# A change to a kernel

A Trainium2 kernel in raw Bass. Each change is traced through the code before it is run; then its result is given, and at the end why.

## The inputs

From the reference program:

~~~python
D_MODEL = 1024
BATCH = 1
SEQ = 256
DEPTH = 2
PLE_DIM = 256
N_MIXERS = 2
D_FF = 2816
FFN_HALF = 0.5
MLA_HEADS = 16
MLA_Q_RANK = 512
MLA_KV_RANK = 256
MLA_NOPE = 64
MLA_ROPE = 32
MLA_V = 64
ROPE_THETA = 10000.0
FOX_HEADS = 16
FOX_HEAD_DIM = 64
Q_BLOCK = 128
EPS = 1e-6
N_MLA_LAYERS = (DEPTH + N_MIXERS - 1) // N_MIXERS
N_FOX_LAYERS = DEPTH // N_MIXERS
DEPTH_2 = 1
BRANCH_W = D_MODEL // 2
POOL_WINDOWS = (2, 4, 8, 16)
N_POOL_GROUPS = len(POOL_WINDOWS)
POOL_GROUP_W = BRANCH_W // N_POOL_GROUPS
DILATED_GROUPS = ((128, 1), (512, 4), (2048, 16))
N_ATT_GROUPS = len(DILATED_GROUPS)
HEAD_DIM = 64
HEADS_PER_GROUP = BRANCH_W // HEAD_DIM
N_ATT_HEADS = N_ATT_GROUPS * HEADS_PER_GROUP
QKV_W = N_ATT_HEADS * HEAD_DIM
NUM_BUCKETS = 32
MAX_DISTANCE = 1024
IN_W = 2 * BRANCH_W + 3 * QKV_W + BRANCH_W + 2 * D_MODEL
RMS_EPS = 1e-6
NEG_INF = -1e30
_drawn_inputs = setup_inputs
def setup_inputs(seed=0):
    out = dict(first_inputs(seed))
    for name, value in second_inputs(seed + 1).items():
        if name != "x":
            out[name + "_2"] = value
    return out
def setup_inputs(seed=0):
    import zlib
    import numpy as np
    out = dict(_drawn_inputs(seed))
    spreads = {}
    factors = {'mla_g_q_lat': 3.292,
     'mla_g_qn': 3.404,
     'mla_g_kn': 3.43,
     'fox_g_qn': 3.068,
     'fox_g_kn': 2.706,
     'norm_gain_2': 3.971,
     'b_gate_2': 28.701,
     'rel_bias_2': 4.641,
     'pool_scale_2': 3.137}
    for name, (base, spread) in spreads.items():
        noise = np.random.default_rng([zlib.crc32(name.encode()), seed]).standard_normal(out[name].shape)
        drawn = base * np.exp(spread * noise) if base else spread * noise
        out[name] = __import__('jax').numpy.asarray(drawn.astype(out[name].dtype))
    for name, factor in factors.items():
        out[name] = (out[name] * factor).astype(out[name].dtype)
    return out
~~~

## The kernel

This version passes the check below. Parts that the changes do not touch are left out, as marked.

~~~python
from contextlib import ExitStack
import numpy as np
import concourse.bass as bass
from concourse import mybir
F32 = mybir.dt.float32
F32R = mybir.dt.float32r
BF16 = mybir.dt.bfloat16
I32 = mybir.dt.int32
ALU = mybir.AluOpType
ACT = mybir.ActivationFunctionType
AX = mybir.AxisListType.X
P = 128
S = 256
NT = S // P
D = 1024
DK = D // P
# ... lines 17 to 28 left out
RING = 4
GC = 2048
# ... lines 31 to 77 left out
    before = {"mla": (1, 1, 1, 0), "fox": (0, 0, 0, 1), "b2": (0, 0, 0, 0)}
# ... lines 79 to 89 left out
def build(nc, I, out):
    with ExitStack() as ctx:
        def sem(name):
            return ctx.enter_context(nc.semaphore(name))
# ... lines 94 to 101 left out
        wh = sb("wh", [P, RING, GC], F32R)
        wl = sb("wl", [P, RING, GC], F32R)
        h = sb("h", [P, NT, D])
        hn = sb("hn", [P, NT, D])
        x_at = top[0]
        xh = sb("xh", [P, DK, S], F32R)
        xl = sb("xl", [P, DK, S], F32R)
# ... lines 109 to 134 left out
            def x(name, shape, dt=F32, offset=None):
                n = int(np.prod(shape[1:])) * (2 if dt == BF16 else 4)
                o = at[0] if offset is None else offset
                at[0] = max(at[0], o + (n + 31) // 32 * 32)
                return nc.alloc_sbuf_tensor_at(name, list(shape), dt, offset=XB + o)
            return x
        x = region()
        ah = x("ah", [P, 2 * FCH, S], F32R)
        al = x("al", [P, 2 * FCH, S], F32R)
        sg = x("sg", [P, 2, NT, 256])
        a_n = x("a_n", [P, 2, NT, 256])
# ... lines 146 to 152 stand in the diff
        qn = x("qn", [P, NT, H * DQ])
        kn = x("kn", [P, NT, H * DQ])
        vn = x("vn", [P, NT, H * HD])
        lat = x("lat", [P, NT, QR + KVR])
        o_l = NT * (H * DQ * 2 + H * HD + QR + KVR) * 4
        lh = x("lh", [P, 6, S], F32R)
        ll = x("ll", [P, 6, S], F32R)
        qkT = x("qkT", [P, 2, 2 * S], offset=o_l)
# ... lines 161 to 184 left out
        zh = x("zh", [P, DK, S], F32R)
        zl = x("zl", [P, DK, S], F32R)
        gts = x("gts", [P, NT, 2 * D])
        o_g = (2 * 3 * NT * 512 + 2 * DK * S) * 4
# ... lines 189 to 204 left out
        mg = x("mg", [P, NT, D])
        fg = x("fg", [P, D])
# ... lines 207 to 215 left out
        acc_t = ctx.enter_context(nc.psum_tensor("acc", [P, NT, 2, 512], F32))
# ... lines 217 to 220 left out
        h_d = nc.dram_tensor("h_by_token", (S, D), F32, kind="Internal")
        def acc(q, t):
            return acc_t[:, t, q % 2, :]
# ... lines 224 to 230 left out
        raw_in = [sem(f"raw_in{i}") for i in range(RING)]
        piece_in = [sem(f"piece_in{i}") for i in range(DK)]
        piece_hi = sem("piece_hi")
        piece_lo = sem("piece_lo")
        warm_set = sem("warm_set")
        hi_done = sem("hi_done")
        lo_done = sem("lo_done")
        w_used = sem("w_used")
        acc_ready = sem("acc_ready")
# ... lines 240 to 245 stand in the diff
        xh_done = sem("xh_done")
        silu_done = sem("silu_done")
        ah_done = sem("ah_done")
        gate_done = sem("gate_done")
        lat_sq = sem("lat_sq")
        lat_rstd = sem("lat_rstd")
        lh_done = sem("lh_done")
        heads_sq = sem("heads_sq")
# ... lines 254 to 284 left out
        def acc_reads(q):
            return 2 * (q // 2) + 2
        def tile_ready(eng, q, t, g, i=0, di=0):
            if t == 0 or g is None:
                eng.wait_ge(acc_ready, q + 1 + di * i)
            else:
                eng.wait_ge(w_used, g + 1 + 2 * di * i)
# ... lines 292 to 310 left out
        def _(sp):
            def room(g, i=0):
                if g >= RING + 2:
                    sp.wait_ge(lo_done, g - RING - 1 + RING * i)
                elif g >= RING:
                    sp.wait_ge(piece_lo, 4 * (g - RING + 1))
            def fetch(g, parts, i=0):
                room(g, i)
                for dst, src in parts:
                    sp.dma_start(dst, src).then_inc(raw_in[g % RING], 16)
# ... lines 321 to 324 left out
            def wide(g, w, row, col=0):
                dst = raw[:, g % RING, :].rearrange("p (k n) -> p k n", k=2)
                src = w[row:row + 256, col:col + D].rearrange("(k p) n -> p k n", p=P)
                fetch(g, [(dst[:, j:j + 1, :], src[:, j:j + 1, :]) for j in range(2)])
            def gate_up(g, w, k, c, i=0):
                dst = raw[:, g % RING, :].rearrange("p (k u n) -> p k u n", k=4, u=2)
                fetch(g, [(dst[:, :, j, :], w[512 * k:512 * k + 512, bass.ds(c * 256 + j * FF, 256)]
                           .rearrange("(k p) n -> p k n", p=P)) for j in range(2)], i)
            def ffn(name, w_in, w_out):
# ... lines 334 to 350 left out
                for c in range(FCH):
                    wide(g0 + 2 * FCH + c, w_out, 256 * c)
            def load_x(t):
                sp.dma_start(h[:, t, :], I["x"][0, t * P:(t + 1) * P, :]).then_inc(x_in[t], 16)
            load_x(0)
            ffn("f0", I["ffn1_w_in"][0], I["ffn1_w_out"][0])
            g = PLAN["mla"][0]
            for k in range(2):
                tall(g + k, I["mla_w_in"][0], 512 * k, QR, LAT - QR)
            for k in range(2):
                tall(g + 2 + k, I["mla_w_in"][0], 512 * k, 0)
            for c in range(2):
                wide(g + 4 + c, I["mla_w_ukv"][0], 0, D * c)
            for c in range(4):
                tall(g + 6 + c, I["mla_w_uq"][0], 0, 4 * DQ * c, 4 * DQ)
            for k in range(4):
                wide(g + 10 + k, I["mla_w_o"][0], 256 * k)
# ... lines 368 to 376 stand in the diff
            for c in range(6):
                for k in range(2):
                    tall(g + 2 * c + k + (c > 0), I["fox_w_in"][0], 512 * k, 512 * c)
                if c == 0:
                    dst = raw[:, (g + 2) % RING, 0:DK * H].rearrange("p (k n) -> p k n", k=DK)
                    src = I["fox_w_in"][0][:, 3 * D:3 * D + H].rearrange("(k p) n -> p k n", p=P)
                    fetch(g + 2, [(dst[:, 4 * j:4 * j + 4, :], src[:, 4 * j:4 * j + 4, :]) for j in range(2)])
            for k in range(4):
                wide(g + 13 + k, I["fox_w_o"][0], 256 * k)
            ffn("f3", I["ffn2_w_in"][1], I["ffn2_w_out"][1])
            ple("p1", 1)
            g = PLAN["b2"][0]
            for c, (what, j) in enumerate(B2_CHUNKS):
                for k in range(2):
                    tall(g + 2 * c + k, I["w_in_2"][0], 512 * k, B2_COL[what] + 512 * j)
            for n, (w, ks) in enumerate([("w_proj_a_2", 2), ("w_proj_b_2", 2), ("w_out_2", 4)]):
                for k in range(ks):
                    wide(g + 32 + 2 * n + k, I[w][0], 256 * k)
# ... lines 395 to 400 left out
        def rows_ready(eng, r, t):
            if r == 0:
                eng.wait_ge(x_in[t], 16)
            elif r in (4, 8):
                eng.wait_ge(h_added, NT * (r // 4 - 1) + t + 1)
            else:
                q = {1: PLAN["f0"][1] + 12, 2: PLAN["mla"][1] + 11 + H, 3: PLAN["f1"][1] + 12,
                     5: PLAN["f2"][1] + 12, 6: PLAN["fox"][1] + 8 + H, 7: PLAN["f3"][1] + 12,
                     9: PLAN["b2"][1] + B2_OUT + 1}[r]
                eng.wait_ge(acc_read[q % 2], acc_reads(q) - 1 + t)
        def x_cols(x, r, k, t):
            if r == 8:
                x = zh if x is xh else zl
# ... lines 414 to 422 left out
        def _(pe):
# ... lines 424 to 427 left out
            def wait_group(g, i=0):
                pe.wait_ge(lo_done, g - 1 + RING * i)
            def open_acc(q, i=0):
                if q >= 2:
                    pe.wait_ge(acc_read[q % 2], acc_reads(q - 2) + 2 * i)
            def open_tile(q, t):
                if q >= 2:
                    pe.wait_ge(acc_read[q % 2], acc_reads(q - 2) - 1 + t)
# ... lines 436 to 438 left out
            def products(dst, hi, lo, rhs_h, rhs_l, first, last):
                pe.matmul(dst, hi, rhs_h, start=first, stop=False)
                pe.matmul(dst, hi, rhs_l, start=False, stop=False)
                return pe.matmul(dst, lo, rhs_h, start=False, stop=last)
            def tall_group(g, q, ah_, al_, k0, kts, n, first, last, x_wait=None):
                s = g % RING
                for k in range(kts):
                    if x_wait:
                        for t in range(NT):
                            x_wait(t, k0 + k)
                    for t in range(NT):
# ... lines 450 to 453 left out
                        if last and t == 0 and k == kts - 1:
                            mm.then_inc(acc_ready, 1)
                mm.then_inc(w_used, 1)
            def wide_tile(g, q, t, ah_, al_, k0, first, last, between=None, x_wait=None):
                s = g % RING
                for k in range(2):
                    if x_wait:
                        x_wait(t, k0 + k)
# ... lines 462 to 470 left out
                    for n in range(2):
                        r = slice(k * D + n * 512, k * D + (n + 1) * 512)
                        mm = pe.matmul(acc(q + n, t), xb, wh[:, s, r], start=False, stop=en)
                        if en and t == 0:
                            mm.then_inc(acc_ready, 1)
                if t == NT - 1:
                    mm.then_inc(w_used, 1)
            def wide_first(g, q, ah_, al_):
                s = g % RING
                for n in range(2):
                    for t in range(NT):
                        open_tile(q + n, t)
                        for k in range(2):
                            r = slice(k * D + n * 512, k * D + (n + 1) * 512)
                            cols = slice(t * P, (t + 1) * P)
                            mm = products(acc(q + n, t), ah_[:, k, cols], al_[:, k, cols], wh[:, s, r], wl[:, s, r],
                                          k == 0, False)
                mm.then_inc(w_used, 1)
            def wide_stage(g0, q, ah_, al_, kts, k_first=0, x_wait=None, between=None, tiled=False):
                if not tiled:
                    open_acc(q)
                    open_acc(q + 1)
                last = kts // 2 - 1
                for t in range(NT):
                    if tiled:
                        open_tile(q, t)
                        open_tile(q + 1, t)
                    for j in range(last + 1):
                        if t == 0:
                            wait_group(g0 + j)
                        wide_tile(g0 + j, q, t, ah_, al_, k_first + 2 * j, j == 0, j == last,
                                  between if t and j == last else None, x_wait)
            def turn(b, cols, src, rows=P, m=ident):
                return pe.transpose(M[0:rows, b, cols], src, m[:, :])
            def turn_rows(name, t, rows=h, opened=None):
                rd = opened or PLAN[name][3]
                for b in (2 * t, 2 * t + 1):
                    open_m(b, rd[b])
                for k in range(DK):
                    o = (k // 2) * P
                    mm = turn(2 * t + k % 2, slice(o, o + P), rows[:, t, k * P:(k + 1) * P])
                    if k >= DK - 2:
                        mm.then_inc(m_ready[2 * t + k % 2], 1)
            def turn_h(name, r):
                def work():
                    rows_ready(pe, r, 0)
                    turn_rows(name, 0)
                return work
            def x_wait(name):
                rd = PLAN[name][3]
                return lambda t, k: pe.wait_ge(m_read[2 * t + k % 2], rd[2 * t + k % 2] + k // 2 + 1)
            def first_fill(name, r, g, q, n=512):
                ready = x_wait(name)
                for t in range(NT):
                    open_tile(q, t)
                    for k in range(DK):
# ... lines 527 to 538 left out
                        if t == 0 and k == DK - 1:
                            mm.then_inc(acc_ready, 1)
                        if t == NT - 1 and k % 4 == 3:
                            mm.then_inc(w_used, 1)
            def ffn(name, nname, r, after, r_after, with_p=None):
# ... lines 544 to 552 left out
                def turn_products(c, i=0):
                    b, q = c % 2, q0 + c
                    pe.wait_ge(acc_read[q % 2], acc_reads(q) + 2 * i)
# ... lines 556 to 598 left out
            def heads(name, nh, dk, q_of, k_of, v_of, qkT_, pr, pT_, ready):
                base = HEADS[name][1]
                sq = PLAN[name][1] + S_FILL[name]
                def step(i):
# ... lines 603 to 611 left out
                    if 0 <= i - 1 < nh:
# ... lines 613 to 622 left out
                        pe.matmul(sc[:, P:3 * P], identb[:, :], causal[:, :],
                                  start=False, stop=True).then_inc(acc_ready, 1)
                    if 0 <= i - 2 < nh:
                        j = i - 2
                        pe.wait_ge(acc_read[(sq + j) % 2], acc_reads(sq + j))
# ... lines 628 to 656 left out
            def turn_latents(ks, fill):
                pe.wait_ge(acc_read[fill % 2], acc_reads(fill))
                for k in ks:
                    if k % 2 == 0:
                        open_m(k // 2, r[k // 2])
                    for t in range(NT):
                        o = (k % 2) * S + t * P
                        mm = turn(k // 2, slice(o, o + P), lat[:, t, k * P:(k + 1) * P])
# ... lines 665 to 667 left out
            for k in range(2):
                wait_group(g + 2 + k)
                tall_group(g + 2 + k, q + 1, xh, xl, 4 * k, 4, QR, k == 0, k == 1)
                if k == 0:
                    turn_latents(range(4, 6), q)
            for c in range(2):
                wide_stage(g + 4 + c, q + 2 + 2 * c, lh, ll, 2, 4,
# ... lines 675 to 685 left out
            def mla_ready(i):
                if i % 8 == 0:
# ... lines 688 to 690 left out
                    pe.wait_ge(acc_read[fill % 2], acc_reads(fill))
            step = heads("mla", H, DQ, lambda i, t: qn[:, t, i * DQ:(i + 1) * DQ],
                         lambda i, t: kn[:, t, i * DQ:(i + 1) * DQ],
                         lambda i, t: vn[:, t, i * HD:(i + 1) * HD], qkT, probs, pT, mla_ready)
            for i in range(H + 3):
                step(i)
            turn_o("mla")
            wide_stage(g + 10, q + 10 + H, xh, xl, DK, 0, o_wait("mla"), turn_h("n2", 2))
            ffn("f1", "n2", 2, "n3", 3, with_p=0)
# ... lines 700 to 710 stand in the diff
            first_fill("n5", 5, g, q)
            open_acc(q + 1)
            wait_group(g + 2)
            tall_group(g + 2, q + 1, xh, xl, 0, DK, H, True, True)
            for c in range(1, 6):
                open_acc(q + 1 + c)
                for k in range(2):
                    wait_group(g + 1 + 2 * c + k)
                    tall_group(g + 1 + 2 * c + k, q + 1 + c, xh, xl, 4 * k, 4, 512, k == 0, k == 1)
# ... lines 720 to 726 left out
            def fox_ready(i):
                if i == 0:
                    pe.wait_ge(m_read[3], r[3] + 1)
                for c in (0, 2, 4):
                    fill = q + fox_fill(c + i // 8)
                    if i % 8 == 0:
                        pe.wait_ge(acc_read[fill % 2], acc_reads(fill))
# ... lines 734 to 739 left out
            wide_stage(g + 13, q + 7 + H, xh, xl, DK, 0, o_wait("fox"), turn_h("n6", 6))
# ... lines 741 to 745 left out
            def even(i):
                if i < NU:
                    grp, n = UNITS[i]
                    for c in B2_QKV[grp][0:2]:
                        fill = q + B2_FILL[c]
                        pe.wait_ge(acc_read[fill % 2], acc_reads(fill))
# ... lines 752 to 767 left out
            def odd(i):
# ... lines 769 to 781 left out
                if i:
# ... lines 783 to 787 left out
                    pe.wait_ge(acc_read[fill % 2], acc_reads(fill))
# ... lines 789 to 807 left out
            def turn_fill(fill, rows):
# ... lines 809 to 813 left out
                mm.then_inc(acc_ready, 1)
            for c in range(len(B2_CHUNKS)):
                open_acc(q + B2_FILL[c])
                if c == 0:
                    rows_ready(pe, 8, 1)
                    turn_rows("n8", 1)
                    ready = x_wait("n8")
# ... lines 821 to 826 left out
                if c == 10:
# ... lines 828 to 835 left out
                    mm.then_inc(acc_ready, 1)
                if c == 11:
                    fill = q + B2_MIX
                    open_acc(fill)
                    pe.wait_ge(acc_read[(q + B2_POOL) % 2], acc_reads(q + B2_POOL))
# ... lines 841 to 844 left out
                    mm.then_inc(acc_ready, 1)
                if c == 12:
                    pe.wait_ge(acc_read[(q + B2_MIX) % 2], acc_reads(q + B2_MIX))
# ... lines 848 to 851 left out
            wide_stage(g + 32, q + B2_PA, yah, yal, 4, 0,
                       lambda t, k: pe.wait_ge(acc_read[(q + B2_YAT) % 2], acc_reads(q + B2_YAT)) if t + k == 0
# ... lines 854 to 857 left out
            wide_stage(g + 34, q + B2_PB, ybh, ybl, 4, 0,
                       lambda t, k: pe.wait_ge(acc_read[(q + B2_YBT) % 2], acc_reads(q + B2_YBT)) if t + k == 0
# ... lines 860 to 864 left out
            wide_stage(g + 36, q + B2_OUT, zh, zl, DK, 0, merged_wait, None, True)
        @block.scalar
        def _(act):
            act.dma_start(ident[:, :], I["c_mats"][0]).then_inc(ident_in, 16)
            act.dma_start(gains[:, :], I["gains"]).then_inc(gains_in, 16)
# ... lines 870 to 872 left out
            def piece(k):
                w = slice(512 * (k % 4), 512 * (k % 4) + 512)
                act.wait_ge(piece_in[k], 16)
                act.activation(wh[:, k // 4, w], raw[:, k // 4, w], ACT.Copy).then_inc(piece_hi, 1)
            def split(g, i=0):
                s, n = g % RING, columns(g)
                act.wait_ge(raw_in[s], raw_at(g) + 32 * i)
                if g >= RING:
                    act.wait_ge(w_used, g - RING + 1 + RING * i)
# ... lines 882 to 891 left out
            def split_to(n):
                for g in range(done[0], min(n, NGROUPS)):
                    split(g)
                done[0] = max(done[0], min(n, NGROUPS))
# ... lines 896 to 899 left out
            def norm(name, r, before=None, gate=False):
                f, rd = PLAN[name][2:]
                for t in range(NT):
                    for k in range(DK):
                        b = 2 * t + k % 2
                        if r + t == 0 and k != 1:
                            piece(max(k - 1, 0))
                        if k < 2:
                            act.wait_ge(m_ready[b], f[b] + 1)
                        else:
                            act.wait_ge(m_read[b], rd[b] + k // 2)
                        c = NORM_GAIN[r] + k
                        act.activation(x_cols(xh, r, k, t), turned(r, k, t), ACT.Copy,
                                       scale=gains[:, c:c + 1]).then_inc(xh_done, 1)
                    if before and t + 1 < NT:
                        before(t + 1)
                    if not gate:
                        squares(r, t)
                        if t + 1 < NT and r:
                            split_to(done[0] + 1)
            def scaled(r, t):
                act.wait_ge(rstd_done, NT * r + t + 1)
                return rstd[:, t:t + 1]
            def ffn(name, r):
                g0, q0, f0, _ = PLAN[name]
                def silus(c, i=0):
                    q, g = q0 + c, g0 + 2 * c + 1
                    for t in range(NT):
# ... lines 928 to 930 left out
                        act.activation(sg[:, c % 2, t, :], acc(q, t)[:, 0:256], ACT.Silu,
                                       scale=rstd[:, t:t + 1]).then_inc(silu_done, 1)
                def round_a(c, i=0):
                    b = c % 2
                    act.wait_ge(m_ready[b], f0[b] + c // 2 + 1 + i)
                    act.activation(ah[:, bass.ds(i * 4 + 2 * c, 2), :],
                                   M[:, b, :].rearrange("p (k n) -> p k n", k=2), ACT.Copy).then_inc(ah_done, 1)
# ... lines 938 to 976 left out
            def round_latents(ks):
                for k in ks:
                    act.wait_ge(m_ready[k // 2], f[k // 2] + 1)
                    c = G_QLAT + k
                    act.activation(lh[:, k, :], M[:, k // 2, (k % 2) * S:(k % 2 + 1) * S], ACT.Copy,
                                   scale=gains[:, c:c + 1]).then_inc(lh_done, 1)
# ... lines 983 to 991 left out
            for c in range(2):
                for n in range(2):
                    fill = q + 2 + 2 * c + n
                    tile_ready(act, fill, 0, g + 4 + c)
                    if c == 0:
                        act.wait_ge(acc_read[fill % 2], acc_reads(fill - 2))
# ... lines 998 to 1005 left out
                for t in range(NT):
                    for n in range(2):
                        fill = q + 2 + 2 * c + n
                        act.wait_ge(acc_read[fill % 2], acc_reads(fill))
                    act.activation(sqb[:, t, 512 * c:512 * c + 512].rearrange("p (h d) -> p h d", d=NOPE),
                                   kn4[:, t, 8 * c:8 * c + 8, 0:NOPE], ACT.Square).then_inc(heads_sq, 1)
            def square_queries(c):
                w = slice(768 * c, 768 * c + 768)
                for t in range(NT):
                    for fill in (PLAN["mla"][1] + 6 + 2 * c, PLAN["mla"][1] + 7 + 2 * c):
                        act.wait_ge(acc_read[fill % 2], acc_reads(fill))
                    act.wait_ge(heads_ss, 2 * NT)
                    act.activation(sqb[:, t, w], qn[:, t, w], ACT.Square).then_inc(heads_sq, 1)
            for c in range(4):
# ... lines 1020 to 1022 left out
                act.activation(qn[:, 0, 384 * c:384 * c + 384], acc(fill, 0)[:, 0:384], ACT.Copy,
                               scale=lrs[:, 0, 0:1]).then_inc(acc_read[fill % 2], 1)
# ... lines 1025 to 1027 left out
            def heads(name, nh, dk, col):
# ... lines 1029 to 1031 left out
                def step(i):
                    if i < nh:
                        tb, tn = i % 2, i // 2
                        act.wait_ge(m_ready[tb], f[tb] + tn + 1)
                        if i >= 2:
                            act.wait_ge(acc_ready, sq + i - 1)
                        act.activation(qkT[0:dk, i % 2, 0:S], M[0:dk, tb, 0:S], ACT.Copy,
                                       scale=headg[0:dk, col:col + 1]).then_inc(m_read[tb], 1)
                    j = i - 1
                    if 0 <= j < nh:
# ... lines 1042 to 1044 left out
                        for t, (a, b) in enumerate(((0, P), (P, 3 * P))):
                            act.activation(probs[:, j % 2, a:b], acc(sq + j, 0)[:, a:b], ACT.Exp,
                                           bias=nmx[:, t, j:j + 1],
                                           scale=hrs[:, t, j:j + 1] if name == "mla" else 1.0,
                                           accum_out=rs[:, t, j:j + 1]).then_inc(acc_read[(sq + j) % 2], 1)
                return step
            def round_rows(fills):
                for b in range(4):
                    act.wait_ge(m_ready[b], fills[b] + 1)
                    t = b // 2
                    act.activation(xh[:, b % 2::2, t * P:(t + 1) * P], M[:, b, :].rearrange("p (k n) -> p k n", k=4),
                                   ACT.Copy).then_inc(oh_done, 1)
# ... lines 1057 to 1060 left out
                    square_queries(1)
                if 1 <= i < 7:
                    split_half((i + 1) % 2)
            round_rows(OT_FILLS["mla"])
            split_to(g + 16)
            norm("n2", 2)
            ffn("f1", 2)
            def ple(name, nname, r, after, r_after):
# ... lines 1069 to 1094 stand in the diff
            g, q, f, r = PLAN["fox"]
            split_to(g + 4)
            for c in range(6):
                e = g + 1 if c == 0 else g + 2 + 2 * c
                fill = q + fox_fill(c)
                if c:
                    split_to(e + 3)
                for t in range(NT):
                    if c == 0 and t:
                        split_to(g + 5)
                    tile_ready(act, fill, t, e)
                    if c < 4:
                        if c >= 2:
                            act.wait_ge(heads_ss, 8 + 2 * (c - 2) + t + 1)
                        act.activation(sqb[:, t, 512 * (c % 2):512 * (c % 2) + 512], acc(fill, t), ACT.Square,
                                       scale=scaled(5, t)).then_inc(heads_sq, 1)
                    else:
                        act.activation(vn[:, t, 512 * (c - 4):512 * (c - 3)], acc(fill, t), ACT.Copy,
                                       scale=rstd[:, t:t + 1]).then_inc(acc_read[fill % 2], 1)
                    if c == 0:
                        if t == 0:
                            act.wait_ge(acc_read[q % 2], acc_reads(q - 2))
                        act.activation(qn[:, t, 0:8 * DF].rearrange("p (h d) -> p h d", d=DF)[:, :, 0:HD],
                                       acc(q, t).rearrange("p (h d) -> p h d", d=HD), ACT.Copy)\
                           .then_inc(acc_read[q % 2], 1)
                if c == 0:
                    act.wait_ge(acc_read[(q + 1) % 2], acc_reads(q + 1))
                    act.activation(fl[:, 1, :, :], fl[:, 0, :, :], ACT.Abs).then_inc(forget_exp, 1)
                    act.wait_ge(forget_exp, 1)
                    act.activation(fl[:, 1, :, :], fl[:, 1, :, :], ACT.Exp, scale=-1.0).then_inc(forget_exp, 1)
# ... lines 1125 to 1133 left out
            norm("n6", 6)
# ... lines 1135 to 1138 left out
            def even(i):
                if i < NU:
                    n = 256 if UNITS[i][0] == 0 else 512
                    act.wait_ge(m_ready[0], hf[0] + 2 * i + 1)
                    act.activation(qT2[:, 0:n], M[:, 0, 0:n], ACT.Copy, scale=HD ** -0.5).then_inc(m_read[0], 1)
                if i:
                    act.wait_ge(m_ready[3], hf[3] + i)
                    act.activation(pT2[:, 1, :], M[:, 3, :], ACT.Copy).then_inc(m_read[3], 1)
            def odd(i):
                if i < NU:
                    grp, n = UNITS[i]
                    for lane in range(2):
                        act.wait_ge(max_done, 2 * H + 2 * i + lane + 1)
                        for m in range(2 if grp == 0 else 4):
                            if grp == 0:
                                t, head, cols = m, 2 * n + lane, slice(m * S, m * S + S)
                            else:
                                t, head, cols = m % 2, 4 * n + 2 * (m // 2) + lane, slice(m * P, m * P + P)
# ... lines 1157 to 1167 left out
            for c, (what, j) in enumerate(B2_CHUNKS):
                fill = q + B2_FILL[c]
                for k in range(2):
# ... lines 1171 to 1178 left out
                    if k == 1:
                        for t in range(NT):
                            if what in ("q", "v"):
                                tile_ready(act, fill, t, g + w)
                                act.activation(qkv[:, j % 2, 0 if what == "q" else 2, t, :], acc(fill, t),
                                               ACT.Copy, scale=scaledp(t)).then_inc(acc_read[fill % 2], 1)
                            elif what in ("a_gate", "b_gp"):
                                tile_ready(act, fill, t, g + w)
                                act.activation((s_a if what == "a_gate" else s_b)[:, t, :], acc(fill, t),
                                               ACT.Silu, scale=scaledp(t)).then_inc(acc_read[fill % 2], 1)
                            elif what == "g":
                                act.wait_ge(acc_read[fill % 2], acc_reads(fill) - 1 + t)
                                part = gts[:, t, 512 * j:512 * j + 512]
                                act.activation(part, part, ACT.Sigmoid).then_inc(gate_done, 1)
# ... lines 1193 to 1201 left out
                if c == 12:
                    pf = q + B2_YAT
                    for k in range(4):
                        act.wait_ge(acc_ready, pf + 1)
                        act.activation(yah[:, k, :], acc(pf, k // 2)[:, (k % 2) * S:(k % 2 + 1) * S], ACT.Copy,
                                       scale=gains[:, G_POOL + k:G_POOL + k + 1]).then_inc(oh_done, 1)
                if c == 14:
                    pf = q + B2_YBT
                    for b in range(2):
                        act.wait_ge(acc_ready, pf + 1)
                        act.activation(ybh[:, 2 * b:2 * b + 2, :], acc(pf, b).rearrange("p (k n) -> p k n", k=2),
                                       ACT.Copy).then_inc(oh_done, 1)
            split_to(g + 39)
            for b in range(4):
# ... lines 1216 to 1219 left out
                act.activation(zh[:, b % 2::2, t * P:(t + 1) * P], M[:, b, :].rearrange("p (k n) -> p k n", k=4),
                               ACT.Copy).then_inc(oh_done, 1)
# ... lines 1222 to 1224 left out
        def _(dve):
            done = [2]
            steps = [0]
            def link(ins):
                steps[0] += 1
                ins.then_inc(v_step, 1)
                dve.wait_ge(v_step, steps[0])
# ... lines 1232 to 1236 left out
            def split(g, i=0):
                s, n = g % RING, columns(g)
                dve.wait_ge(hi_done, g - 1 + RING * i)
# ... lines 1240 to 1249 left out
            def split_to(n):
                for g in range(done[0], min(n, NGROUPS)):
                    split(g)
                done[0] = max(done[0], min(n, NGROUPS))
            def rest(name, r, t):
                for k in range(DK):
# ... lines 1256 to 1258 left out
                    dve.wait_ge(xh_done, NT * DK * r + DK * t + k + 1)
                    c = NORM_GAIN[r] + k
                    dve.scalar_tensor_tensor(x_cols(xl, r, k, t), turned(r, k, t), gains[:, c:c + 1],
                                             x_cols(xh, r, k, t).bitcast(F32),
                                             ALU.mult, ALU.subtract).then_inc(m_read[b], 1)
            def scaled(r, t):
                dve.wait_ge(rstd_done, NT * r + t + 1)
                return rstd[:, t:t + 1]
# ... lines 1267 to 1379 left out
            for t in range(NT):
                dve.wait_ge(lat_sq, 2 * t + 2)
                dve.tensor_scalar(kpe[:, t, :], acc(q, t)[:, KVR:KVR + ROPE], scaled(1, t), None, ALU.mult)
                dve.tensor_scalar(lat[:, t, QR:QR + KVR], acc(q, t)[:, 0:KVR], rstd[:, t:t + 1], None,
                                  ALU.mult).then_inc(acc_read[q % 2], 1)
# ... lines 1385 to 1407 left out
            dve.wait_ge(acc_read[q % 2], acc_reads(q))
# ... lines 1409 to 1424 left out
            def scale_keys(c):
                for t in range(NT):
# ... lines 1427 to 1430 left out
                    dve.tensor_tensor(kv[:, :, NOPE:DQ], kpe[:, t, :].unsqueeze(1).to_broadcast([P, 8, ROPE]),
                                      by.to_broadcast([P, 8, ROPE]), ALU.mult).then_inc(heads_ready, 1)
# ... lines 1433 to 1444 left out
            for c in range(4):
# ... lines 1446 to 1448 left out
                dve.tensor_scalar(qn[:, 1, 384 * c:384 * c + 384], acc(fill, 1)[:, 0:384], lrs[:, 0, 1:2], None,
                                  ALU.mult).then_inc(acc_read[fill % 2], 1)
# ... lines 1451 to 1455 left out
            def heads(name, nh, dk, col):
                f, r = HEADS[name]
                sq = PLAN[name][1] + S_FILL[name]
                def step(i):
                    j = i - 1
                    if 0 <= j < nh:
                        dve.wait_ge(acc_ready, sq + j + 1)
                        sc = acc(sq + j, 0)
                        if name == "mla":
# ... lines 1465 to 1469 left out
                            dve.tensor_tensor(nmx[:, :, j], mx, hrs[:, 0:NT, j], ALU.mult).then_inc(max_done, 1)
# ... lines 1471 to 1474 left out
                    if i < nh:
                        tb, tn = i % 2, i // 2
                        dve.wait_ge(m_ready[tb], f[tb] + tn + 1)
                        if i >= 2:
                            dve.wait_ge(acc_ready, sq + i - 1)
                        dve.wait_ge(m_read[tb], r[tb] + 2 * tn + 1)
                        dve.tensor_scalar(qkT[0:dk, i % 2, S:2 * S], M[0:dk, tb, S:2 * S],
                                          headg[0:dk, col:col + 1], None, ALU.mult).then_inc(m_read[tb], 1)
                    j = i - 2
                    if 0 <= j < nh:
# ... lines 1485 to 1488 left out
                        dve.wait_ge(acc_read[(sq + j) % 2], acc_reads(sq + j))
                        dve.reciprocal(rin[:, :, j:j + 1], rs[:, :, j:j + 1]).then_inc(rin_done, 1)
                    j = i - 3
                    if 0 <= j < nh:
                        dve.wait_ge(m_ready[3], f[3] + j + 1)
                        dve.wait_ge(rin_done, (0 if name == "mla" else H) + j + 1)
                        dve.tensor_tensor(hn[:, :, j * HD:(j + 1) * HD],
                                          M[:, 3, 0:2 * HD].rearrange("p (t d) -> p t d", t=NT),
                                          rin[:, :, j:j + 1].to_broadcast([P, NT, HD]), ALU.mult)\
                           .then_inc(m_read[3], 1)
                return step
            def rest_rows(done):
                for b in range(4):
                    t = b // 2
                    dve.wait_ge(oh_done, done + b + 1)
                    dve.tensor_tensor(xl[:, b % 2::2, t * P:(t + 1) * P],
                                      M[:, b, :].rearrange("p (k n) -> p k n", k=4),
                                      xh[:, b % 2::2, t * P:(t + 1) * P].bitcast(F32), ALU.subtract)\
                       .then_inc(m_read[b], 1)
            def attention_out(name, step, g, q, o, r, nname):
# ... lines 1509 to 1518 left out
                rest(nname, r, 0)
                residual(q, g + o + 3, 1.0, 1)
                split_to(done[0] + 1)
                rest(nname, r, 1)
            attention_out("mla", heads("mla", H, DQ, 1), g, q + 10 + H, 10, 2, "n2")
            ffn("f1", 2, "n3")
            def ple(name, nname, r, after):
                g, q, _, _ = PLAN[name]
# ... lines 1527 to 1542 stand in the diff
                split_to(done[0] + 1)
            ple("p0", "n3", 3, "n4")
            ffn("f2", 4, "n5")
            g, q, f, r = PLAN["fox"]
            split_to(g + 4)
            def sum_heads(c):
                for t in range(NT):
                    dve.wait_ge(heads_sq, 8 + 2 * c + t + 1)
# ... lines 1551 to 1553 left out
            def scale_heads(c):
                dst, fill = (qf, kf)[c // 2], q + fox_fill(c)
                if c == 0:
                    dve.wait_ge(acc_read[fill % 2], acc_reads(fill))
                for t in range(NT):
                    dve.wait_ge(heads_rstd, 8 + 2 * c + t + 1)
                    o = dst[:, t, 8 * (c % 2):8 * (c % 2) + 8, 0:HD]
                    e = dve.tensor_tensor(o, o if c == 0 else heads3(acc(fill, t), HD),
                                          hrs[:, t, 8 * (c % 2):8 * (c % 2) + 8].unsqueeze(2).to_broadcast([P, 8, HD]),
                                          ALU.mult)
# ... lines 1564 to 1569 left out
            for t in range(NT):
                tile_ready(dve, q + 1, t, g + 2)
                dve.scalar_tensor_tensor(fl[:, 0, t, :], acc(q + 1, t)[:, 0:H], scaled(5, t), bf[:, :],
                                         ALU.mult, ALU.add).then_inc(acc_read[(q + 1) % 2], 1)
# ... lines 1574 to 1578 left out
            for c in range(1, 4):
# ... lines 1580 to 1584 left out
                if c == 1:
# ... lines 1586 to 1590 left out
                    dve.tensor_scalar(kf[:, :, :, HD + 1], dec, -1.0, None, ALU.mult).then_inc(m_read[3], 1)
# ... lines 1592 to 1665 left out
            for c, (what, j) in enumerate(B2_CHUNKS):
# ... lines 1667 to 1686 left out
                if c == 11:
                    pf = q + B2_MIX
                    for t in range(NT):
                        tile_ready(dve, pf, t, None)
                        dve.wait_ge(acc_read[(q + B2_FILL[10]) % 2], acc_reads(q + B2_FILL[10]))
# ... lines 1692 to 1720 left out
            for t in range(NT):
                for n in range(2):
                    fill = q + B2_PB + n
                    tile_ready(dve, fill, t, g + 35)
                    cols = slice(512 * n, 512 * n + 512)
# ... lines 1726 to 1745 left out
        def _(pool):
            steps = [0]
            def link(ins):
                steps[0] += 1
                ins.then_inc(p_step, 1)
                pool.wait_ge(p_step, steps[0])
# ... lines 1752 to 1754 left out
            def norm(r):
                for t in range(NT):
                    pool.wait_ge(sq_done, NT * r + t + 1)
                    inverse_rms(rstd[:, t:t + 1], ssq[:, t:t + 1], 1, D, rstd_done)
# ... lines 1759 to 1921 left out
def kernel(**inputs):
# ... lines 1923 to 1937 left out
    feed, I = {}, {}
    for name, a in arrays.items():
        feed[f"in_{name}_dram"] = a
        I[name] = nc.dram_tensor(f"in_{name}_dram", a.shape, mybir.dt.from_np(a.dtype), kind="ExternalInput").ap()
# ... lines 1942 to 1945 left out
~~~

## The check

Each version is built for the chip and then run in the instruction-level simulator with its race detector on. The run must end, and the outputs must be finite and agree with the reference within bounds. A version can fail by a data race, a semaphore race, a deadlock, NaN or inf, wrong values, a read of memory that it has not written, or a refusal by the build. The simulator fills memory that was never written with NaN and refuses most reads of bytes that still belong to an earlier tile.

## Change 1, to the kernel above

~~~diff
--- before.py
+++ after.py
@@ -146,7 +146,6 @@
         p_n = x("p_n", [P, NT, PLE])
         ph = x("ph", [P, 2, S], F32R)
         pl = x("pl", [P, 2, S], F32R)
-        pp = x("pp", [P, NT, D])
         x = region()
         gate = x("gate", [P, NT, D])
         x = region()
@@ -240,6 +239,7 @@
         acc_read = [sem(f"acc_read{i}") for i in range(2)]
         m_ready = [sem(f"m_ready{i}") for i in range(4)]
         m_read = [sem(f"m_read{i}") for i in range(4)]
+        proj_ready = sem("proj_ready")
         h_added = sem("h_added")
         sq_done = sem("sq_done")
         rstd_done = sem("rstd_done")
@@ -368,9 +368,9 @@
             ffn("f1", I["ffn2_w_in"][0], I["ffn2_w_out"][0])
             def ple(name, i):
                 g = PLAN[name][0]
-                wide(g, I["ple_w_proj"][i], 0)
                 for k in range(4):
-                    wide(g + 1 + k, I["ple_w_gate"][i], 256 * k)
+                    wide(g + k, I["ple_w_gate"][i], 256 * k)
+                wide(g + 4, I["ple_w_proj"][i], 0)
             ple("p0", 0)
             ffn("f2", I["ffn1_w_in"][1], I["ffn1_w_out"][1])
             g = PLAN["fox"][0]
@@ -700,11 +700,26 @@
             def ple(name, nname, r, after, r_after):
                 g, q, _, _ = PLAN[name]
                 fr = PLAN["f1" if name == "p0" else "f3"][3][2]
-                wide_stage(g, q, ph, pl, 2, 0, lambda t, k: pe.wait_ge(m_read[2], fr + 1) if t + k == 0 else None,
-                           None, True)
-                rows_ready(pe, r, 1)
-                turn_rows(nname, 1)
-                wide_stage(g + 1, q + 2, xh, xl, DK, 0, x_wait(nname), turn_h(after, r_after), True)
+                ready = x_wait(nname)
+                def gate_wait(t, k):
+                    if t == 0 and k == DK - 2:
+                        rows_ready(pe, r, 1)
+                        turn_rows(nname, 1)
+                    ready(t, k)
+                wide_stage(g, q, xh, xl, DK, 0, gate_wait, None, True)
+                wait_group(g + 4)
+                pe.wait_ge(m_read[2], fr + 1)
+                s = (g + 4) % RING
+                for t in range(NT):
+                    for n in range(2):
+                        open_tile(q + 2 + n, t)
+                        for k in range(2):
+                            if t + n + k == 3:
+                                turn_h(after, r_after)()
+                            w = slice(k * D + n * 512, k * D + (n + 1) * 512)
+                            mm = products(acc(q + 2 + n, t), ph[:, k, t * P:(t + 1) * P], pl[:, k, t * P:(t + 1) * P],
+                                          wh[:, s, w], wl[:, s, w], k == 0, k == 1)
+                        mm.then_inc(acc_ready if t == 0 else (proj_ready, w_used)[n], 1)
             ple("p0", "n3", 3, "n4", 4)
             ffn("f2", "n4", 4, "n5", 5)
             g, q, f, r = PLAN["fox"]
@@ -1069,26 +1084,16 @@
                 g, q, _, _ = PLAN[name]
                 def sigmoids(t):
                     for n in range(2):
-                        fill = q + 2 + n
-                        tile_ready(act, fill, t, g + 4)
-                        act.activation(gate[:, t, 512 * n:512 * n + 512], acc(fill, t), ACT.Sigmoid,
-                                       scale=scaled(r, t)).then_inc(acc_read[fill % 2], 1)
-                def project(t):
-                    for t in range(NT):
-                        split_to(g + 3 + t)
-                        for n in range(2):
-                            tile_ready(act, q + n, t, g)
-                            if t == 0:
-                                act.wait_ge(acc_read[(q + n) % 2], acc_reads(q + n - 2))
-                            act.activation(pp[:, t, 512 * n:512 * n + 512], acc(q + n, t), ACT.Copy)\
-                               .then_inc(acc_read[(q + n) % 2], 1)
-                norm(nname, r, project, True)
-                split_to(g + 5)
+                        tile_ready(act, q + n, t, g + 3)
+                        act.activation(gate[:, t, 512 * n:512 * n + 512], acc(q + n, t), ACT.Sigmoid,
+                                       scale=scaled(r, t)).then_inc(acc_read[(q + n) % 2], 1)
+                norm(nname, r, lambda t: split_to(g + 4), True)
                 for t in range(NT):
                     squares(r, t)
                 sigmoids(0)
                 split_to(g + 7)
-                norm(after, r_after, sigmoids)
+                sigmoids(1)
+                norm(after, r_after)
             ple("p0", "n3", 3, "n4", 4)
             ffn("f2", 4)
             norm("n5", 5)
@@ -1527,16 +1532,22 @@
                 def embed(t):
                     for n in range(2):
                         fill = q + 2 + n
-                        dve.wait_ge(acc_read[fill % 2], acc_reads(fill) - 1 + t)
+                        if t == 0:
+                            dve.wait_ge(acc_ready, fill + 1)
+                        elif n == 0:
+                            dve.wait_ge(proj_ready, 1 if name == "p0" else 2)
+                        else:
+                            dve.wait_ge(w_used, g + 5)
                         dve.wait_ge(acc_read[(q + n) % 2], acc_reads(q + n))
                         cols = slice(512 * n, 512 * n + 512)
-                        link(dve.tensor_tensor(gate[:, t, cols], gate[:, t, cols], pp[:, t, cols], ALU.mult))
+                        dve.tensor_tensor(gate[:, t, cols], acc(fill, t), gate[:, t, cols], ALU.mult)\
+                           .then_inc(acc_read[fill % 2], 1)
+                        dve.wait_ge(acc_read[fill % 2], acc_reads(fill) - 1 + t)
                         e = dve.tensor_tensor(h[:, t, cols], h[:, t, cols], gate[:, t, cols], ALU.add)
                         if n:
                             e.then_inc(h_added, 1)
-                split_to(g + 5)
+                split_to(g + 7)
                 embed(0)
-                split_to(g + 7)
                 rest(after, r + 1, 0)
                 embed(1)
                 rest(after, r + 1, 1)
~~~

### Trace

1. Hunks in order.
 - `pp` leaves the overlay region; `gate` keeps its own region.
 - `proj_ready` is a new semaphore.
 - SP: gate weights become groups g..g+3 and the projection becomes g+4.
 - PE: gate products use fills q, q+1, with `turn_rows(nname, 1)` at t=0, k=6. The projection uses q+2, q+3, with `turn_h` before its last product.
 - ACT: `project` is gone. Sigmoids read q+n and wait on g+3, and splitting before tile 1 reaches g+4 exclusive.
 - DVE: `split_to(g+7)` comes first. The product reads acc(q+2+n, t) from PSUM, with `acc_read` as the link to the add.

2. Group numbering. SP fetches four `wide` groups g..g+3 from `ple_w_gate`, then `wide(g + 4, ...)`. PE uses `wide_stage(g, ...)` with j=0..3 and then `wait_group(g + 4)`. Every group is wide with two DMAs, so the five raw-arrival counts keep their sizes. The names agree.

3. PE completion counts. In `wide_tile`, `acc_ready` rises for q and q+1 at t=0, and `w_used` rises once per group at t=1, reaching g+4. The projection gives `acc_ready` for q+2 (t=0,n=0) and q+3 (t=0,n=1), then `proj_ready` at t=1,n=0 and `w_used` at t=1,n=1, reaching g+5. DVE waits for `fill + 1`, then `proj_ready` 1 or 2 by name, then `w_used` g+5. Exactly one `proj_ready` increment exists per call. The Trainium skill's tensor page states that matmuls complete in program order, so each wait covers the preceding k=0 product too.

4. Accumulator reuse. Let R be acc_reads(q+n). ACT brings `acc_read[(q+n)%2]` to R-1 at t=0 and R = acc_reads(q+n) at t=1. `open_tile(q+2+n, 0)` waits acc_reads(q+n)-1, that is R-1, and `open_tile(q+2+n, 1)` waits R. The four (t, n) slices are separate 2 KiB banks. DVE reading (0,n) while PE writes (1,n) therefore does not share a bank.

5. Can the two incrementing engines be confused on `acc_read`? Before its product DVE waits for `acc_reads(q + n)`, so both gate tiles have been counted. Its t=0 product gives R+1 = acc_reads(q+2+n)-1, and t=1 gives R+2. The wait before each add, `acc_reads(fill) - 1 + t`, is exactly those values.

6. The removed `project` also held `act.wait_ge(acc_read[(q + n) % 2], acc_reads(q + n - 2))`. Does the first sigmoid increment now race with DVE's residual increments? ACT must first finish `norm` for t=1, which waits for the tile-1 transposes. PE issued those after `rows_ready(pe, r, 1)`, which waits for the tile-1 count of the last output fill. `open_tile` adds only the tile-0 count. For the n=0 parity the order depends on DVE handling n=0 before n=1, the natural order of its in-order queue; the residual body is left out. Nothing printed opposes it.

7. Same-engine hazard in `embed`. The product writes gate[:,t,cols] and the add reads it. The removed `link` is replaced by `.then_inc(acc_read...)` and its wait, so the completion semaphore orders the pair. One PSUM input and one SBUF input with an SBUF output is legal for VectorE.

8. Xh reuse and early rows. `turn_h` fires at t=1,n=1,k=1. It needs `h_added` for tile 0, hence `embed(0)`, which needs acc_ready q+4, all sigmoids and DVE's splits through g+6. ACT's g+6 split needs `w_used` g+3, and its tile-1 sigmoid needs g+4; both come from the gate stage. Nothing there waits for g+5, so this place does not cycle. The transposes follow all gate matmuls, so ACT's new xh writes come after those reads. The open sum in acc(q+3,1) resumes with k=1 in its own bank; the transposes go to M.

9. Do the weight splits cycle? After norm tile 0, ACT splits up to group g+3. Group g+3 needs `w_used` g, meaning f1 is finished. After the first sigmoids, group g+4 needs g+1, which PE supplies at gate t=1, j=0. PE can run all of gate t=1 once xh/xl tile 1 exists. DVE's g+4..g+6 follow ACT's.

10. A sharper question concerns tile 1 on DVE. PE now waits for group g+3's low half before it transposes tile 1, whereas formerly group g sufficed. If DVE enters `rest(nname, r, 1)` before splitting g+3, it waits for xh_done while PE waits for lo_done g+2: a cycle. That `rest` belongs to the DVE `ffn`, whose lines are left out, as is the number of splits before it. ACT's side is printed and reaches g+3 in time. The matching `attention_out` puts only `split_to(done[0] + 1)` there, with its starting count unseen. The old `split_to(g + 5)` shows only that the count was no higher than g+5. This remains open, not proved.

11. Memory lifetimes. `ph` is now read after tile-1 normalisation. `gate` occupies 8192 bytes from the region base and `ah` alone takes 22 x 1024 = 22528 bytes, so gate cannot overwrite ph. Gate's first write follows PE's t=0 gate products, which follow f1's ah reads. The `m_read[2]` wait for `fr + 1` still precedes ph use. The destination of `squares` is left out; squares for the next norm can overlap the final projection product, and no printed line places that scratch over ph.

12. State across norms. Sigmoids(1) precedes `norm(after, ...)` on ACT, so rstd is read before the squares that lead Pool to rewrite it. `embed(1)` waits for w_used g+5, and h tile 1 was transposed long before. Both ple calls repeat the same counts.

13. Weighing. The riskiest printed access is DVE's PSUM product followed by the add, closed by `acc_read` at acc_reads(fill)-1+t. The remaining exposure is a deadlock through the unseen DVE split order in step 10. No printed line completes that cycle, so the forecast is a pass with reserve.

Verdict before the run: it passes the check (chance of passing: 64 in 100).

### Result

The version passed the check. It also gave the right result on a Trainium2 chip.

## Why change 1 passed

A near version failed with a semaphore race:

~~~text
SemaphoreRace: DVE (I-9201) increments semaphore 127:acc_read0 from 56 to 57 and is not ordered after PE (I-2997)'s wait for it >= 56, which can be met by Activation (I-7302) (incremented it to 56) and also by this update: on hardware the wait may pass after either.
~~~

From that version to this one:

~~~diff
--- before.py
+++ after.py
@@ -1539,5 +1539,5 @@
                         else:
                             dve.wait_ge(w_used, g + 5)
-                        dve.wait_ge(acc_read[(q + n) % 2], acc_reads(q + n) - 1 + t)
+                        dve.wait_ge(acc_read[(q + n) % 2], acc_reads(q + n))
                         cols = slice(512 * n, 512 * n + 512)
                         dve.tensor_tensor(gate[:, t, cols], acc(fill, t), gate[:, t, cols], ALU.mult)\
~~~

The risky point is that `acc_read[(q + n) % 2]` is raised by ACT's sigmoids and then by DVE's projection products, while PE reopens the same banks through it. Let R = `acc_reads(q + n)`. The sigmoids bring the count to R-1 and R, and `open_tile(q + 2 + n, 1)` waits for R. `acc_ready` already lets DVE read projection tile 0 while ACT may still owe gate tile 1. `dve.wait_ge(acc_read[(q + n) % 2], acc_reads(q + n))` holds DVE's first product until R, so only ACT can supply that count and DVE's two products make R+1 and R+2.

The near version waited for `acc_reads(q + n) - 1 + t`, which is R-1 at t = 0. DVE's tile-0 increment could then supply R before ACT's second sigmoid. The message names this on `acc_read0`: PE waits for 56, Activation reaches 56, and DVE's step to 57 could meet the wait too. With R = 56 these are likely `open_tile(q + 2, 1)`, `sigmoids(1)` and `embed(0)`. On a chip PE could then overwrite `acc(q, 1)` before the sigmoid reads it (not run).

The rule, from the message and the repair: an increment that is not meant to meet a `>=` wait, but could also meet it in place of one that is, must be ordered after that wait or after the increments that are meant to meet it. The later DVE wait before the add gives the product-to-add order that `link` gave.

The trace in hindsight. Step 5 decided it: it named the full-count DVE wait and the sequence R, R+1, R+2, and step 4 named the bank reopening that depends on it. Step 13 ranks the product-to-add pair as riskiest; the near run shows the earlier wait in step 5 was the delicate one.

Step 10 is false in "shows only that the count was no higher than g+5": `split_to` runs over `range(done[0], min(n, NGROUPS))` and keeps a larger `done[0]`, so it bounds nothing.

Steps 6, 10 and 11 rested on left-out lines: the residual body, DVE's split count in `ffn`, and the scratch of `squares`. The passing run settles these doubts for the checker: no deadlock, race or overwrite was reported. The chip run adds a right result there.

To carry over. When a change lets a second engine increment a bank-release semaphore that the first engine still owes counts on, and that increment is not meant to meet the wait for those counts, check that the second engine's increment is ordered after the first's full count, or after the wait that needs that count, not only after the count of the matching tile.
